# A change to a kernel

A Trainium2 kernel in Tile. Each change is traced through the code before it is run; then its result is given, and at the end why.

## The inputs

From the reference program:

~~~python
D_MODEL = 1024
BATCH = 1
SEQ = 256
DEPTH = 1
N_HEADS_A = 8
HEAD_DIM_A = 64
WIDTH_A = N_HEADS_A * HEAD_DIM_A
KV_RANK = 256
N_HEADS_IDX = 8
HEAD_DIM_IDX = 64
TOPK_MAX = 256
Q_BLOCK = 128
N_BUCKETS = 32
MAX_DISTANCE = 128
N_HEADS_M = 4
HEAD_DIM_M = 128
WIDTH_M = N_HEADS_M * HEAD_DIM_M
CONV_WIDTH = 4
CHUNK = 64
N_GROUPS = 4
EXPERTS_PER_GROUP = 4
N_EXPERTS = N_GROUPS * EXPERTS_PER_GROUP
TOP_K_EXP = 2
D_EXPERT = 512
LN_EPS = 1e-5
ALPHA = (2.0 * DEPTH) ** 0.25
BETA = (8.0 * DEPTH) ** -0.25
IN_SPLITS = (
    WIDTH_A,
    KV_RANK,
    N_HEADS_IDX * HEAD_DIM_IDX,
    HEAD_DIM_IDX,
    N_HEADS_IDX,
    2 * WIDTH_M,
    WIDTH_M,
    N_HEADS_M,
    N_HEADS_M,
    WIDTH_M,
    D_MODEL,
    D_MODEL,
)
D_IN = sum(IN_SPLITS)
kernel_name = "hybrid_dsa_mlstm_hmoe_deepnorm"
_drawn_inputs = setup_inputs
def setup_inputs(seed: int = 0) -> dict:
    key = jax.random.key(seed)
    ks = jax.random.split(key, 26)
    n = lambda k, shape, s: jax.random.normal(k, shape, jnp.float32) * s
    L = DEPTH
    return {
        "x": n(ks[0], (BATCH, SEQ, D_MODEL), 1.0),
        "w_in": n(ks[1], (L, D_MODEL, D_IN), D_MODEL ** -0.5),
        "conv_w": n(ks[2], (L, CONV_WIDTH, 2 * WIDTH_M), CONV_WIDTH ** -0.5),
        "conv_b": n(ks[3], (L, 2 * WIDTH_M), 0.02),
        "kv_norm_g": 1.0 + n(ks[4], (L, KV_RANK), 0.02),
        "w_uk": n(ks[5], (L, KV_RANK, N_HEADS_A, HEAD_DIM_A), KV_RANK ** -0.5),
        "w_uv": n(ks[6], (L, KV_RANK, N_HEADS_A, HEAD_DIM_A), KV_RANK ** -0.5),
        "rel_bias": n(ks[7], (N_BUCKETS, N_HEADS_A), 0.5),
        "b_i": n(ks[8], (L, N_HEADS_M), 0.1),
        "b_f": jnp.linspace(3.0, 6.0, N_HEADS_M, dtype=jnp.float32)[None, :] + n(ks[9], (L, N_HEADS_M), 0.1),
        "mh_norm_g": 1.0 + n(ks[10], (L, N_HEADS_M, HEAD_DIM_M), 0.02),
        "w_up_a": n(ks[11], (L, WIDTH_A, D_MODEL), WIDTH_A ** -0.5),
        "w_up_m": n(ks[12], (L, WIDTH_M, D_MODEL), WIDTH_M ** -0.5),
        "w_out": n(ks[13], (L, D_MODEL, D_MODEL), BETA * D_MODEL ** -0.5),
        "ln1_g": 1.0 + n(ks[14], (L, D_MODEL), 0.02),
        "ln1_b": n(ks[15], (L, D_MODEL), 0.02),
        "w_grp": n(ks[16], (L, D_MODEL, N_GROUPS), D_MODEL ** -0.5),
        "b_grp": n(ks[17], (L, N_GROUPS), 0.01),
        "w_rt": n(ks[18], (L, D_MODEL, N_EXPERTS), D_MODEL ** -0.5),
        "b_rt": n(ks[19], (L, N_EXPERTS), 0.01),
        "w_gate": n(ks[20], (L, N_EXPERTS, D_MODEL, D_EXPERT), D_MODEL ** -0.5),
        "w_up": n(ks[21], (L, N_EXPERTS, D_MODEL, D_EXPERT), D_MODEL ** -0.5),
        "w_down": n(ks[22], (L, N_EXPERTS, D_EXPERT, D_MODEL), BETA * D_EXPERT ** -0.5),
        "ln2_g": 1.0 + n(ks[23], (L, D_MODEL), 0.02),
        "ln2_b": n(ks[24], (L, D_MODEL), 0.02),
    }
def setup_inputs(seed=0):
    import zlib
    import numpy as np
    out = dict(_drawn_inputs(seed))
    spreads = {}
    factors = {'conv_b': 6.664,
     'kv_norm_g': 8.0,
     'b_i': 64.0,
     'mh_norm_g': 31.042,
     'b_grp': 25.476,
     'b_rt': 31.262,
     'ln2_g': 8.467,
     'ln2_b': 8.276}
    for name, (base, spread) in spreads.items():
        noise = np.random.default_rng([zlib.crc32(name.encode()), seed]).standard_normal(out[name].shape)
        drawn = base * np.exp(spread * noise) if base else spread * noise
        out[name] = jnp.asarray(drawn.astype(out[name].dtype))
    for name, factor in factors.items():
        out[name] = (out[name] * factor).astype(out[name].dtype)
    return out
~~~

## The kernel

This version passes the check below. Parts that the changes do not touch are left out, as marked.

~~~python
import math
from contextlib import ExitStack
import concourse.bass as bass
import concourse.tile as tile
from concourse import mybir
from concourse.masks import make_identity
from concourse._compat import with_exitstack
F32 = mybir.dt.float32
F32R = mybir.dt.float32r
BF16 = mybir.dt.bfloat16
I32 = mybir.dt.int32
AF = mybir.ActivationFunctionType
ALU = mybir.AluOpType
AX = mybir.AxisListType
P = 128
D = 1024
KC = D // P
S = 256
NB = S // P
TOPK = S // 4
HA = 8
HM = 4
NE = 16
NG = 4
NR = 24
CAP = 64
PLAN = ((128,), (64, 64), (32, 32, 32, 32), (32, 32, 32, 32), (32,))
ORDER = (1, 2, 0, 3, 4)
ALONE = (32,)
CUTS = ((0, 512), (512, 320), (832, 192))
LAST = ((0, 0, 1024), (1, 0, 640), (1, 640, 384))
NSTAT = 4
EPS = 1e-5
ALPHA = 2.0 ** 0.25
NEG = -3.0e38
SENT = -3.39e38
MASKED = -1.0e30
NCST = 80
SLOT = 2048
RINGS = {"raw": (2, 3, 4), "split": (6, 7, 8, 9)}
X_PLACE = 24
UPS_PLACE = 10
YP_PLACES = (13, 17)
Y_PLACE = 18
APART = 3
KEPT = (Y_PLACE,)
NWARM = 8
# ... lines 48 to 50 left out
LOADS = {'qa1': 3, 'v0': 1, 'qk0': 1, 'qk2': 1, 'o1': 1, 'ua0': 2, 'ua1': 1, 'g0': 1, 'g1': 1, 'um0': 1, 'um1': 1, 'g4': 1, 'g5': 0, 'g7': 1, 'n0': 0, 'n1': 2, 'n2': 1, 'n3': 3}
POOLED = ("q1", "qk0", "qk1", "qk2", "qk3", "qa0", "qa1")
AHEAD = 2
@with_exitstack
def tile_layer(ctx: ExitStack, tc: tile.TileContext, x, w_in, cst, rows, toep, w_uk, w_uv,
               w_up_a, w_up_m, w_out, w_router, b_router, w_gate, w_up, w_down, out):
    nc = tc.nc
    PSUM = bass.MemoryType.PSUM
    cpool = ctx.enter_context(tc.tile_pool(name="cpool", bufs=1))
    wk = ctx.enter_context(tc.tile_pool(name="wk", bufs=1))
    ring = ctx.enter_context(tc.tile_pool(name="ring", bufs=1))
    ps_acc = ctx.enter_context(tc.tile_pool(name="ps_acc", bufs=3, space=PSUM))
    ps_tp = ctx.enter_context(tc.tile_pool(name="ps_tp", bufs=2, space=PSUM))
    ps_sm = ctx.enter_context(tc.tile_pool(name="ps_sm", bufs=3, space=PSUM))
    def slot(name, i, dt=F32):
        return ring.tile([P, SLOT], dt, tag=f"s{i}", name=name)
    def slot3(name, i, k, dt=F32):
        return slot(name, i, dt).rearrange("p (k n) -> p k n", k=k)
    def after(first, *then):
        for t in then:
            tc.add_manual_dep(t.ins, first.ins.name, mybir.DependencyInfo(mybir.DependencyClass.NoSync, mybir.DependencyReason.SCHED_ONLY),
                              reason="order")
# ... lines 73 to 75 left out
    def place(kind):
        i = turn[kind]
        turn[kind] += 1
        if kind == "we" and i >= len(rings[kind]):
            i = 0
            turn[kind] = 1
            rings[kind] = tuple(p for p in rings[kind] if p not in KEPT)
        return rings[kind][i % len(rings[kind])]
    def release(*places):
        rings["we"] += places
        room[0] += len(places)
    def acc_tile(name):
        return ps_acc.tile([P, 512], F32, tag="acc", name=name)
    def tp_tile(name):
        return ps_tp.tile([P, 512], F32, tag="tp", name=name)
    def sm_tile(name):
        return ps_sm.tile([P, 512], F32, tag="sm", name=name)
# ... lines 93 to 105 left out
    def load(*a):
        loads.append(nc.sync.dma_start(*a))
        if len(loads) > 1:
            after(loads[-2], loads[-1])
# ... lines 110 to 120 left out
        for k0 in range(0, KC, kk):
# ... lines 122 to 126 left out
    def take(nm):
        load_upto(order.index(nm) + (AHEAD if len(rings["raw"]) > 2 else 1))
        return raws[nm], cols[nm][1]
    def load_upto(i):
        for m in order[:i + 1]:
            if m not in raws:
                load_piece(m)
    def was_split(nm):
        if len(rings["raw"]) == 2:
            load_upto(order.index(nm) + 2)
# ... lines 137 to 144 left out
    cst_sb = cpool.tile([P, NCST], F32, name="cst_sb")
# ... lines 146 to 154 left out
    ident = cpool.tile([P, P], F32, name="ident")
    make_identity(nc, ident)
    tiny = cpool.tile([P, 1], F32, name="tiny")
# ... lines 158 to 161 left out
    identb = cpool.tile([P, P], BF16, name="identb")
    nc.gpsimd.tensor_copy(identb, ident)
    ones = cpool.tile([P, P], F32, name="ones")
    nc.gpsimd.memset(ones, 1.0)
    nhalf = cpool.tile([P, 8], F32, name="nhalf")
    nc.gpsimd.memset(nhalf, -0.5)
    before = cpool.tile([P, P], F32, name="before")
    nc.gpsimd.memset(before, 1.0)
    nc.gpsimd.affine_select(before, before, pattern=[[1, P]], compare_op=ALU.is_gt, fill=0.0,
                            base=0, channel_multiplier=-1)
    iota1 = cpool.tile([P, P], F32, name="iota1")
    nc.gpsimd.iota(iota1, pattern=[[1, P]], base=1, channel_multiplier=0, allow_small_or_imprecise_dtypes=True)
    iotae = cpool.tile([P, NE], F32, name="iotae")
    nc.gpsimd.iota(iotae, pattern=[[1, NE]], base=0, channel_multiplier=0, allow_small_or_imprecise_dtypes=True)
    gsel = cpool.tile([NE, 4, NE], F32, name="gsel")
# ... lines 177 to 187 left out
    caps = cpool.tile([P, NE], F32, name="caps")
# ... lines 189 to 194 left out
    split_log = []
    def split(raw, k, n, prev=(), pool=False):
        t = slot("split", place("split"), F32R)
        hi = t[:, :k * n].rearrange("p (k n) -> p k n", n=n)
        lo = t[:, SLOT - k * n:].rearrange("p (k n) -> p k n", n=n)
        a = nc.scalar.copy(hi, raw)
        b = (nc.gpsimd if pool else nc.vector).tensor_tensor(lo, raw, hi.bitcast(F32), op=ALU.subtract)
        if prev:
            after(prev[0], a)
            after(prev[1], b)
        split_log.append((a, b))
        return hi, lo
    def mm3(o, ah, al, bh, bl, start, stop, then=None):
        i = nc.tensor.matmul(o, ah, bh, start=start, stop=False)
        if then is not None:
            after(then, i)
        nc.tensor.matmul(o, ah, bl, start=False, stop=False)
        return nc.tensor.matmul(o, al, bh, start=False, stop=stop)
# ... lines 213 to 217 left out
    def behind(a, d):
        if chain:
            after(chain[-1][0], a)
            after(chain[-1][1], d)
        chain.append((a, d))
    def c_part(kp, then=None):
        for kc in range(2 * kp, 2 * kp + 2):
            hi, lo = (c_parts[kc // 4][:, i, kc % 4, :] for i in range(2))
            for m in range(2):
                ms = slice(m * P, (m + 1) * P)
                mm3(ps_c[m], hi[:, ms], lo[:, ms], xh[:, kc, :], xl[:, kc, :], kc == 0, kc == KC - 1, then)
    for kp in range(KC // 2):
        pt = tp_tile(f"xt{kp}").rearrange("p (k t) -> p k t", k=2)
# ... lines 231 to 250 left out
    wtiles = {}
    def loads_in_order(units, first):
        seq = []
        for n, (key, es) in enumerate(units):
            gate_ = (n, n, key, es, 0)
            down_ = [(n - 1, n) + units[n - 1] + (2,)] if n else []
            seq += [gate_] + down_ if n % 2 else down_ + [gate_]
            seq.append((n, n, key, es, 1))
        seq.append((len(units) - 1, len(units)) + units[-1] + (2,))
        return [(key, e, wi, i, hf) for n, at, key, es, wi in seq if n >= first
                for hf in range(2) for i, e in enumerate(es)]
# ... lines 262 to 265 left out
    for ws in PLAN:
# ... lines 267 to 276 left out
        for key, e, wi, i, hf in pend[:count]:
# ... lines 278 to 299 left out
    def load_apart():
        key, e, wi, i, hf = apart
        src = (w_gate, w_up, w_down)[wi][e].rearrange("(p k) f -> p k f", p=P)
        wtiles[key, wi, i, hf] = []
        for k in range(4):
            v = wk.tile([P, 512], F32, tag=("w2", "w2b")[k // 2], name="weq", bufs=2)
            load(v, src[:, hf * 4 + k, :])
            wtiles[key, wi, i, hf].append(v)
    def used(count):
        room[0] += count
        load_experts(count)
    def ahead(nm):
        load_experts(LOADS.get(nm, 0))
    def consumed(count):
        keep = sum(p is None or p in KEPT for p in taken[gone[0]:gone[0] + count])
        gone[0] += count
        used(count - keep)
    def proj_T(nm, emit, first=None, each=None):
        raw, n = take(nm)
        ps = acc_tile("accT").rearrange("p (c t) -> p c t", c=2)
# ... lines 320 to 339 left out
        ps = acc_tile("accK").rearrange("p (b n) -> p b n", b=NB) if n <= 256 else None
        ps = [ps[:, b, :] for b in range(NB)] if ps is not None else [acc_tile("accK")[:, :n] for b in range(NB)]
# ... lines 342 to 358 left out
    rstd = cpool.tile([P, NB], F32, name="rstd")
# ... lines 360 to 365 left out
    def emit_c(ps):
        sq = wk.tile([P, 2, S], F32, tag="w2", name="sq", bufs=2)
        for c in range(2):
            i = nc.scalar.activation(sq[:, c, :], ps[c], AF.Square)
            chain.append((i, nc.vector.tensor_scalar(cn[:, c, :], ps[c], kvg[:, c:c + 1], None, op0=ALU.mult)))
        pq = sm_tile("pq")
        for b in range(NB):
            for c in range(2):
                nc.tensor.matmul(pq[:, b:b + 1], sq[:, c, b * P:(b + 1) * P], ones[:, 0:1], start=c == 0, stop=c == 1)
        nc.vector.tensor_scalar(rstd, pq[:, 0:NB], 1.0 / 256.0, EPS, op0=ALU.mult, op1=ALU.add)
        nc.gpsimd.tensor_tensor(rstd, rstd, nhalf[:, :NB], op=ALU.pow)
    emit_c(ps_c)
    widT = wk.tile([72, S], F32, tag="hT", name="widT")
    wid = cpool.tile([P, NB, 8], F32, name="wid")
    q_i = []
    def emit_q(c, ps):
        for h, (own, other) in enumerate(((lower, upper), (upper, lower))):
            q_i.append(nc.scalar.copy(qi[own, c, h, :], ps[own]))
            nc.vector.tensor_tensor(qi[other, c, h, :], ps[own], qi[own, c, h, :].bitcast(F32), op=ALU.subtract)
    def emit_kq(ps, rows):
        k = ps[lower, 1, :]
        for half in (lower, upper):
            nc.scalar.copy(ki[half, 0, :], k)
        emit_q(3, ps[:, 0, :])
        for h, half in enumerate((lower, upper)):
            nc.vector.tensor_tensor(ki[half, 1 + h, :], k, ki[lower, 0, :].bitcast(F32), op=ALU.subtract)
        nc.vector.tensor_copy(widT[64:72, :], ps[64:72, 1, :])
    proj_T("kq", emit_kq)
    rb = wk.tile([P, S], F32, tag="oh", name="rb")
    dg = wk.tile([P, S], F32, tag="w2", name="dg", bufs=2)
# ... lines 396 to 400 left out
    nc.vector.tensor_tensor(cn, cn, rb.unsqueeze(1).to_broadcast([P, 2, S]), op=ALU.mult)
# ... lines 402 to 423 left out
    for b in range(NB):
        K = (b + 1) * P
        sc = wk.tile([P, S], F32, tag="sc", name=f"sc{b}", bufs=2)[:, :K]
# ... lines 427 to 445 left out
    def select(b, between={}):
        K, sc = (b + 1) * P, scs[b]
        for i in range(TOPK // 8):
            m8 = wk.tile([P, 8], F32, tag="m8", name="m8", bufs=2)
# ... lines 450 to 453 left out
        mk = wk.tile([P, S], BF16, tag="mk", name=f"mk{b}", bufs=2)[:, :K]
# ... lines 455 to 484 left out
    def attend(b):
        K = (b + 1) * P
        nmx = wk.tile([P, HA], F32, tag="nmx", name=f"nmx{b}")
        sm = wk.tile([P, HA], F32, tag="smm", name=f"sm{b}")
        po = sm_tile(f"po{b}")
        for hq in range(2):
            L = a45[hq][:, 0:1024].rearrange("p (h k) -> p h k", h=4)[:, :, :K]
# ... lines 492 to 517 left out
        oa = wk.tile([P, 512], F32, tag="w2", name=f"oa{b}", bufs=2)
        nc.vector.tensor_tensor(oa.rearrange("p (h d) -> p h d", h=HA), po.rearrange("p (h d) -> p h d", h=HA),
                                sm.unsqueeze(2).to_broadcast([P, HA, 64]), op=ALU.mult)
        pt = tp_tile(f"oat{b}").rearrange("p (c t) -> p c t", c=4)
# ... lines 522 to 534 left out
    G = gsl[:, :HM * (S + P)].rearrange("p (h t) -> p h t", h=HM)
    mxp = wk.tile([64, S + 4], F32R, tag="w2", name="mxp", bufs=2)
# ... lines 537 to 543 left out
    def emit_v1(b, ps):
        nc.scalar.copy(vm[:, b, 2:4, :P], ps[:, :256].rearrange("p (h d) -> p h d", h=2))
        nc.scalar.copy(gif[:, b, :], ps[:, 256:264])
# ... lines 547 to 590 left out
        def emit_qk(ps, rows, i=i):
            for c2 in range(2):
                c = i * 2 + c2
                nc.scalar.activation(cq[:, c, :], ps[:, c2, :], AF.Identity, bias=convb[:, c:c + 1], scale=convw[:, c, 3:4])
            for c2 in range(2):
                c = i * 2 + c2
                for j in range(3):
                    sh = 3 - j
                    nc.vector.scalar_tensor_tensor(cq[:, c, sh:], ps[:, c2, :S - sh], convw[:, c, j:j + 1], cq[:, c, sh:],
                                                   op0=ALU.mult, op1=ALU.add)
# ... lines 601 to 617 left out
    hms = [wk.tile([P, HM, P], F32, tag="w2b", name=f"hm{b}", bufs=2) for b in range(NB)]
    def recall(b, hp):
# ... lines 620 to 626 left out
        st = wk.tile([P, 3, 2], F32, tag="st", name=f"st{b}{hp}", bufs=2)
# ... lines 628 to 635 left out
        for h2 in range(2):
            h = hp * 2 + h2
            nc.vector.scalar_tensor_tensor(hm[:, h, :], pn[:, h2, :P], st[:, 2, h2:h2 + 1], so[:, b, h * P:(h + 1) * P],
                                           op0=ALU.mult, op1=ALU.mult)
    def hm_parts(b, prev):
        hm = hms[b]
        pt = tp_tile(f"hmt{b}").rearrange("p (c t) -> p c t", c=4)
        for h in range(HM):
            after(prev, nc.tensor.transpose(pt[:, h, :], hm[:, h, :], ident))
        for h in range(HM):
            hi = hmT[:, 0, h, b * P:(b + 1) * P]
            nc.scalar.mul(hi, pt[:, h, :], mhg[:, h:h + 1])
            last = nc.vector.scalar_tensor_tensor(hmT[:, 1, h, b * P:(b + 1) * P], pt[:, h, :], mhg[:, h:h + 1], hi.bitcast(F32),
                                           op0=ALU.mult, op1=ALU.subtract)
        return last
    gbr = [wk.tile([8, P], F32, tag="mk", name="gbr", bufs=2) for _ in range(2)]
# ... lines 652 to 670 left out
    def up_a(i, ps):
        nc.scalar.copy(ups[:, 2 * i:2 * i + 2, :], ps)
    def up_m(i, ps):
        sums[i] = ps
    def gate_piece(i, first=None):
        def emit(ps, rows):
            gated[i] = wk.tile([P, 2, S], F32, tag="w2" if i < 4 else "w2b", name="gated", bufs=2)
            gated_i[i] = nc.scalar.activation(gated[i], ps, AF.Sigmoid)
        return proj_T(f"g{i}", emit, first)
    def a_chunk(i):
        ds = slice(2 * i, 2 * i + 2)
        nc.vector.tensor_tensor(ups[:, ds, :], ups[:, ds, :], gated[i], op=ALU.mult)
    def y_chunk(i):
        ds = slice(2 * i, 2 * i + 2)
        m = gated[i + 4]
        nc.vector.tensor_tensor(m, m, sums[i], op=ALU.mult)
        add_i = (nc.vector if i == 3 else nc.gpsimd).tensor_tensor(m, m, ups[:, ds, :], op=ALU.add)
        for b in range(NB):
            bs = slice(b * P, (b + 1) * P)
            nc.scalar.copy(yp[b][:, 0, ds, :], m[:, :, bs])
            nc.vector.tensor_tensor(yp[b][:, 1, ds, :], m[:, :, bs], yp[b][:, 0, ds, :].bitcast(F32), op=ALU.subtract)
        return add_i
    where, wo = {}, {}
    def out_split(i):
        raw, n = take(f"n{i}")
        where[i], wo[i] = [], []
        for k0 in (0, 4):
            if (i, k0) == (3, 4):
                rings["split"], turn["split"] = (raw_at["n2"],), 0
            where[i].append(rings["split"][turn["split"] % len(rings["split"])])
            wo[i].append(split(raw(k0, 4), 4, n))
        was_split(f"n{i}")
    def out_part(b, i, ps, kcs):
        for kc in kcs:
            hi, lo = (t[:, kc % 4, :] for t in wo[i][kc // 4])
            mm3(ps, yp[b][:, 0, kc, :], yp[b][:, 1, kc, :], hi, lo, kc == 0, kc == KC - 1)
# ... lines 707 to 720 left out
    wrs = wk.tile([P, KC, 2, NR], F32, tag="wrs", name="wrs")
# ... lines 722 to 724 left out
    br = wk.tile([1, 2, NR], F32, name="br")
# ... lines 726 to 729 left out
    nc.vector.tensor_tensor(wr, wr, ln1gT.unsqueeze(2).to_broadcast([P, KC, NR]), op=ALU.mult)
    wsum = wk.tile([P, 2, NR], F32, tag="hT", name="wsum")
# ... lines 732 to 735 left out
    rsum = wk.tile([P, 2, NR], F32, name="rsum")
    nc.vector.tensor_copy(rsum, psr)
    nc.vector.memset(rsum[:, 1, NG:8], NEG)
    mr = wk.tile([P, NB, 2, 8], F32, name="mr")
# ... lines 740 to 748 left out
    bst = wk.tile([P, NB, 3, 6], F32, name="bst")
    mv = wk.tile([P, NB, 2], F32, name="mv")
    nm = wk.tile([P, NB, 3], F32, name="nm")
    msk = wk.tile([P, NB, NE], F32, name="msk")
    cmb = wk.tile([P, NB, NE], F32, name="cmb")
    pm1 = wk.tile([P, NB, NE], F32, name="pm1")
    zTt = {}
    def z_add(b, c0, w, ps, i):
        xs = x_sb[:, b, c0:c0 + w]
        nc.vector.scalar_tensor_tensor(xs, xs, ALPHA, ps, op0=ALU.mult, op1=ALU.add)
        nc.vector.bn_stats(bst[:, b, i, :], xs)
    def z_T(b, c0, w):
        pt = tp_tile(f"zt{b}{c0}")[:, :w].rearrange("p (k t) -> p k t", t=P)
        ts = [nc.tensor.transpose(pt[:, k, :], x_sb[:, b, c0 + k * P:c0 + (k + 1) * P], ident) for k in range(w // P)]
        if (b, c0 // 512) not in zTt:
            zTt[b, c0 // 512] = wk.tile([P, 4, P], F32, tag="w2b" if b else "w2", name="zT", bufs=2)
        nc.scalar.copy(zTt[b, c0 // 512][:, c0 % 512 // P:(c0 % 512 + w) // P, :], pt)
        return ts
    def z_part(b, c0, w, ps, i):
        z_add(b, c0, w, ps, i)
        z_T(b, c0, w)
    hi_i = []
    def stats(b):
        nc.vector.bn_aggr(mv[:, b, :], bst[:, b, 0:b + 2, :])
        nc.vector.tensor_scalar(nm[:, b, 0:1], mv[:, b, 1:2], EPS, None, op0=ALU.add)
        nc.gpsimd.tensor_tensor(nm[:, b, 0:1], nm[:, b, 0:1], nhalf[:, 0:1], op=ALU.pow)
        i = nc.vector.tensor_scalar(nm[:, b, 1:2], mv[:, b, 0:1], -1.0, None, op0=ALU.mult)
        nc.vector.tensor_tensor(nm[:, b, 2:3], nm[:, b, 0:1], nm[:, b, 1:2], op=ALU.mult)
        return i
    def xhat(b, k0, k1):
        cs = slice(k0 * P, k1 * P)
        xs = xn[b, k0 // 4 * 4][:, k0 % 4 * P:(k1 - 1) % 4 * P + P]
        n_i = nc.scalar.activation(xs.rearrange("p (k q) -> p k q", k=k1 - k0), x_sb[:, b, :].rearrange("p (q k) -> p k q", k=KC)[:, k0:k1, :],
                                   AF.Identity, bias=nm[:, b, 2:3], scale=nm[:, b, 0:1])
        if hi_i:
            after(hi_i[-1], n_i)
        hi_i.append(nc.scalar.copy(x1h[:, b, cs], xs))
    def xlow(b, k0, k1):
        cs = slice(k0 * P, k1 * P)
        xs = xn[b, k0 // 4 * 4][:, k0 % 4 * P:(k1 - 1) % 4 * P + P]
        return nc.vector.tensor_tensor(x1l[:, b, cs], xs, x1h[:, b, cs].bitcast(F32), op=ALU.subtract)
    plog, routed = {}, {}
    def score(b, k0, k1):
        if k0 == 0:
            plog[b] = sm_tile(f"plog{b}")[:, :NR]
        for kc in range(k0, k1):
            i = nc.tensor.matmul(plog[b], zTt[b, kc // 4][:, kc % 4, :], wr[:, kc, :], start=kc == 0, stop=kc == KC - 1)
        return i
    def route(b, pl_i):
# ... lines 798 to 802 left out
        lg = wk.tile([P, NR], F32, tag="lg", name=f"lg{b}", bufs=2)
        t = wk.tile([P, NR], F32, tag="lgt", name=f"lgt{b}", bufs=2)
        t_i = nc.vector.scalar_tensor_tensor(t, rsum[:, 0, :], nm[:, b, 1:2], pl, op0=ALU.mult, op1=ALU.add)
        nc.vector.scalar_tensor_tensor(lg, t, nm[:, b, 0:1], rsum[:, 1, :], op0=ALU.mult, op1=ALU.add)
        gg = wk.tile([P, 8], F32, tag="gg", name=f"gg{b}", bufs=2)
# ... lines 808 to 810 left out
        el = wk.tile([P, NG, 4], F32, tag="el", name=f"el{b}", bufs=2)
        elf = el.rearrange("p g e -> p (g e)")
        nc.vector.tensor_tensor(el, lg[:, 8:24].rearrange("p (g e) -> p g e", g=NG), gg[:, 0:NG].unsqueeze(2).to_broadcast([P, NG, 4]), op=ALU.add)
        m8 = wk.tile([P, 8], F32, tag="m8", name="m8r", bufs=2)
# ... lines 815 to 824 left out
    def rank(b):
        m = msk[:, b, :]
        if b == 0:
            pp = sm_tile("ppos0")[:, :NE]
            nc.tensor.matmul(pp, before, msk[:, 0, :], start=True, stop=True)
        else:
            pp = ppos1
            nc.tensor.matmul(pp, before, msk[:, 1, :], start=False, stop=True)
        return nc.vector.scalar_tensor_tensor(pm1[:, b, :], pp, 1.0, m, op0=ALU.add, op1=ALU.mult)
    def weigh(b):
        lg, elf, m8, m = routed[b]
        sc4 = wk.tile([P, 8], F32, tag="sc4", name=f"sc4{b}", bufs=2)
        nc.vector.tensor_scalar(sc4[:, 0:1], mr[:, b, 0, 0:1], -1.0, None, op0=ALU.mult)
        nc.vector.tensor_scalar(sc4[:, 1:2], m8[:, 0:1], -1.0, None, op0=ALU.mult)
        after(hi_i[-1], nc.scalar.activation(lg[:, 0:NG], lg[:, 0:NG], AF.Exp, bias=sc4[:, 0:1], accum_out=sc4[:, 2:3]))
        nc.scalar.activation(elf, elf, AF.Exp, bias=sc4[:, 1:2])
        nc.vector.tensor_tensor(elf, elf, m, op=ALU.mult)
        nc.vector.tensor_reduce(sc4[:, 3:4], elf, AX.X, ALU.add)
        nc.vector.tensor_tensor(sc4[:, 4:5], sc4[:, 2:3], sc4[:, 3:4], op=ALU.mult)
        nc.vector.reciprocal(sc4[:, 4:5], sc4[:, 4:5])
        nc.vector.tensor_scalar(cmb[:, b, :], elf, sc4[:, 4:5], None, op0=ALU.mult)
    ps = [acc_tile("accZ") for b in range(NB)]
# ... lines 847 to 852 left out
        for kcs in ((range(6), range(6, KC)), (range(KC),))[i]:
# ... lines 854 to 860 left out
    ps = acc_tile("accZ")
# ... lines 862 to 867 left out
    ps = acc_tile("accZ")[:, :256]
# ... lines 869 to 874 left out
    xn = {(0, k0): wk.tile([P, 512], F32, tag="w2", name="xn", bufs=2) for k0 in (0, 4)}
# ... lines 876 to 883 left out
    ps = acc_tile("accZ")[:, :256]
# ... lines 885 to 900 left out
    xg = xgp.rearrange("p (k t) -> p k t", k=KC)
    xn.update({(1, k0): xgp[:, D + k0 * P:D + k0 * P + 512] for k0 in (0, 4)})
    OH = wk.tile([P, NB, 2 * P], F32R, tag="oh", name="oh")
    def first_onehot(b):
        return nc.vector.tensor_tensor(OH[:, b, :].rearrange("p (e j) -> p e j", e=NSTAT),
                                       iota1[:, :CAP].unsqueeze(1).to_broadcast([P, NSTAT, CAP]),
                                       pm1[:, b, 0:NSTAT].unsqueeze(2).to_broadcast([P, NSTAT, CAP]), op=ALU.is_equal)
    after(nm_i, first_onehot(0))
    ps_x = [(tp_tile if k < 2 else acc_tile)("pxf")[:, :2 * P] for k in range(4)]
    def first_gather(b, then=None):
        for k in range(4):
            for i, part in enumerate((x1h, x1l)):
                t = nc.tensor.matmul(ps_x[k], part[:, b, k * P:(k + 1) * P], OH[:, b, :], start=b + i == 0, stop=b + i == 2)
                if then is not None:
                    after(then, t)
                then = t
        return then
# ... lines 918 to 920 left out
    route(1, x_i)
    def runs(ws):
        o, q = [], 0
        for i, w in enumerate(ws):
            if i and ws[i - 1] == w:
                o[-1][1] += 1
            else:
                o.append([i, 1, w, q])
            q += w
        return o
    def onehot(us):
        OH = wk.tile([P, NB, 2 * P], F32R, tag="oh", name="oh")
        for u, (key, es, ws, pm, cm) in enumerate(us):
            if ws == ALONE:
                for b in range(NB):
                    nc.vector.tensor_scalar(OH[:, b, :P].rearrange("p (e j) -> p e j", e=4), iota1[:, :32].unsqueeze(1).to_broadcast([P, 4, 32]),
                                            pm[:, b, 0:1], None, op0=ALU.is_equal)
                continue
            for i, n, w, q in runs(ws):
                for b in range(NB):
                    nc.vector.tensor_tensor(OH[:, b, u * P + q:u * P + q + n * w].rearrange("p (e j) -> p e j", e=n),
                                            iota1[:, :w].unsqueeze(1).to_broadcast([P, n, w]),
                                            pm[:, b, i:i + n].unsqueeze(2).to_broadcast([P, n, w]), op=ALU.is_equal)
        return OH
    def scaled(xg, k, n, even, odd):
        return (nc.scalar.activation(xg[:, k, :n], even, AF.Identity, bias=ln1bq[:, k:k + 1], scale=ln1gq[:, k:k + 1]),
                nc.vector.tensor_scalar(xg[:, k + 1, :n], odd, ln1gq[:, k + 1:k + 2], ln1bq[:, k + 1:k + 2], op0=ALU.mult, op1=ALU.add))
    def gather(OH, n, kcs=range(KC), xg=xg):
        for k0 in kcs[::2]:
            ps = tp_tile("pxg").rearrange("p (k t) -> p k t", k=2)
            for k in range(2):
                for i, (b, part) in enumerate(((0, x1h), (0, x1l), (1, x1h), (1, x1l))):
                    nc.tensor.matmul(ps[:, k, :n], part[:, b, (k0 + k) * P:(k0 + k + 1) * P], OH[:, b, :n],
                                            start=i == 0, stop=i == 3)
            xg_i, _ = scaled(xg, k0, n, ps[:, 0, :n], ps[:, 1, :n])
        return xg_i
    def slots(unit):
        q, least = 0, min(unit[2])
        for i, w in enumerate(unit[2]):
            for t in range(q, q + w, least):
                yield i, slice(t, t + least), {"tile_position": (0, t)} if least < 64 else {}
            q += w
    def back(OH, u, unit):
        cm = unit[4]
        us = slice(u * P, (u + 1) * P)
        pt = tp_tile("poht")
        for b in range(NB):
            nc.tensor.transpose(pt[:, b * P:(b + 1) * P], OH[:, b, us].bitcast(F32), ident)
        OHT = wk.tile([P, S], F32R, tag="sc", name="oht", bufs=2)
        nc.scalar.copy(OHT, pt[:, :S])
        pc = sm_tile("pcw")
        for b in range(NB):
            nc.tensor.matmul(pc[:, 0:len(unit[1])], OH[:, b, us].bitcast(F32), cm[:, b, :], start=b == 0, stop=b == 1)
        cw = wk.tile([P, 1], F32, tag="cw", name="cw", bufs=2)
        for i, ss, _ in ((0, slice(0, P), {}),) if unit[2] == ALONE else slots(unit):
            nc.vector.tensor_copy(cw[ss, :], pc[ss, i:i + 1])
        return OHT, cw
    def product_alone(unit, wi):
        pp = acc_tile("pp")
        for hf in range(2):
            for k in range(4):
                t = slice(k * 32, k * 32 + 32)
                nc.tensor.matmul(pp[t, :], xga[:, hf * 4 + k, :], wtiles[unit[0], wi, 0, hf][k], start=hf == 0, stop=hf == 1,
                                 tile_position=(0, k * 32))
            consumed(1)
        return pp
    def product(ps, unit, wi, u, halves=range(2)):
        for hf in halves:
            for kc in range(hf * 4, hf * 4 + 4):
                for i, ss, kw in slots(unit):
                    last = nc.tensor.matmul(ps[ss, :], xg[:, kc, u * P + ss.start:u * P + ss.stop], wtiles[unit[0], wi, i, hf][kc % 4],
                                            start=kc == 0, stop=kc == KC - 1, **kw)
            consumed(len(unit[1]))
        return last
    def gate(unit, u, psg=None):
        if unit[2] == ALONE:
            part = wk.tile([P, 512], F32, tag="w2", name="part", bufs=2)
            nc.scalar.copy(part, product_alone(unit, 0))
            psg = acc_tile("psg")
            nc.tensor.matmul(psg, fold, part, start=True, stop=True)
        elif psg is None:
            psg = acc_tile("psg")
            product(psg, unit, 0, u)
        sg = wk.tile([P, 512], F32, tag="w2", name="sg", bufs=2)
        nc.scalar.activation(sg, psg, AF.Silu)
        return sg
    def up_h(unit, u, sg, cw):
        if unit[2] == ALONE:
            psu = product_alone(unit, 1)
        else:
            psu = acc_tile("psu")
            product(psu, unit, 1, u)
        h = wk.tile([P, 4, P], F32, tag="w2b", name="h", bufs=2)
        nc.vector.scalar_tensor_tensor(h.rearrange("p j q -> p q j"), psu.rearrange("p (q j) -> p q j", j=4), cw[:, 0:1],
                                       sg.rearrange("p (q j) -> p q j", j=4), op0=ALU.mult, op1=ALU.mult)
        return h
    def hidden_T(h, alone=False):
        pt = tp_tile("pht").rearrange("p (j t) -> p j t", j=4)
        for j in range(4):
            if alone:
                nc.tensor.matmul(pt[:, j, :], h[:, j, :], fold, start=True, stop=True)
            else:
                nc.tensor.transpose(pt[:, j, :], h[:, j, :], ident)
        hT = wk.tile([P, 4, P], F32, tag="hT", name="hT")
        nc.scalar.copy(hT, pt)
        return hT
    def down_part(unit, hT, y, c0, n):
        nh, o = divmod(c0, 512)
        first = None
        psd = acc_tile("psd")[:, :n]
        for j in range(4):
            t = slice(j * 32, j * 32 + 32)
            i = nc.tensor.matmul(psd[t, :], hT[:, j, t], wtiles[unit[0], 2, 0, nh][j][:, o:o + n], start=True, stop=True, tile_position=(0, j * 32))
            first = first or i
        nc.scalar.copy(y[:, c0:c0 + n], psd)
        return first, i
    def y_parts(y, psd, c0, n):
        ys = slice(c0, c0 + n)
        nc.scalar.copy(y[:, 0, ys], psd)
        nc.vector.tensor_tensor(y[:, 1, ys], psd, y[:, 0, ys].bitcast(F32), op=ALU.subtract)
    def combine_part(y, OHT, b, c0, n):
        ys = slice(c0, c0 + n)
        pc = sm_tile("pcomb")[:, :n]
        parts = [(OHT[:, b * P:(b + 1) * P], y[:, i, ys]) for i in range(2)] if len(y.shape) == 3 else [(OHT[:, b * P:(b + 1) * P].bitcast(F32), y[:, ys])]
        i = [nc.tensor.matmul(pc, o, v, start=i == 0, stop=i == len(parts) - 1) for i, (o, v) in enumerate(parts)]
        nc.vector.tensor_tensor(acc[:, b, ys], acc[:, b, ys], pc, op=ALU.add)
        return i
    def y_tile():
        return slot("y", Y_PLACE, F32R).rearrange("p (i n) -> p i n", i=2)
    def down(unit, h):
        hT, y = hidden_T(h), y_tile()
        psd = [acc_tile("psd") for _ in range(2)]
        for hf in range(2):
            for nh in range(2):
                for j in range(hf * 2, hf * 2 + 2):
                    for i, ss, kw in slots(unit):
                        nc.tensor.matmul(psd[nh][ss, :], hT[:, j, ss], wtiles[unit[0], 2, i, hf][j % 2][:, nh * 512:nh * 512 + 512],
                                         start=j == 0, stop=j == 3, **kw)
                if hf:
                    y_parts(y, psd[nh], nh * 512, 512)
            consumed(len(unit[1]))
        return y
    def combine(y, OHT):
        for nh in range(2):
            for b in range(NB):
                combine_part(y, OHT, b, nh * 512, 512)
    first = [("u0", (0, 1), (CAP, CAP), pm1[:, :, 0:2], cmb[:, :, 0:2]), ("u1", (2, 3), (CAP, CAP), pm1[:, :, 2:4], cmb[:, :, 2:4])]
    oh_i = first_onehot(1)
    after(oh_i, xlow(1, 2, 4))
# ... lines 1070 to 1072 left out
    psg0 = acc_tile("psg")
    psg_i = product(psg0, first[0], 0, 0, (0,))
    crow = wk.tile([P, NE], F32, name="crow")
# ... lines 1076 to 1081 left out
    pmx = wk.tile([NE, 4, NE], F32, name="pmx")
    ccol = wk.tile([NE, 4], F32, name="ccol")
# ... lines 1084 to 1093 left out
    eid = wk.tile([1, NE], I32, name="eid")
    eid_i = nc.vector.tensor_copy(eid, pid[0:1, 0:NE])
    eidf = wk.tile([1, NE], F32, name="eidf")
# ... lines 1097 to 1105 left out
    gbp = wk.tile([64, S + 8], F32R, tag="wrs", name="gbp")
# ... lines 1107 to 1121 left out
    def beyond():
        assert not pend
        n_more = nc.values_load(nex[0:1, 0:1], min_val=0, max_val=2 * NE, skip_runtime_bounds_check_because="a sum of counts")
        item = wk.tile([P, 1], F32, tag="nmx", name="item")
        nc.gpsimd.memset(item, 0.0)
        with tc.If(n_more > 0):
            with tc.For_i(0, n_more, 1):
                sel, t = (wk.tile([P, NE], F32, tag="el", name=f"more{i}", bufs=2) for i in range(2))
                pmx2 = wk.tile([P, NB, 2, NE], F32, tag="mk", name="pmx2", bufs=2)
                pick = wk.tile([P, NB, 2, 1], F32, tag="gg", name="pick", bufs=2)
                base = wk.tile([P, 1], F32, tag="sc4", name="base", bufs=2)
                mid = wk.tile([1, 2], F32, tag="lg", name="mid", bufs=2)
                midi = wk.tile([1, 1], I32, tag="lgt", name="midi", bufs=2)
                nc.vector.tensor_scalar(t, since, item[:, 0:1], None, op0=ALU.is_le)
                nc.vector.scalar_tensor_tensor(sel, upto, item[:, 0:1], t, op0=ALU.is_gt, op1=ALU.mult)
                nc.vector.tensor_scalar(t, since, item[:, 0:1], -float(P), op0=ALU.subtract, op1=ALU.mult)
                nc.vector.tensor_tensor(t, t, caps, op=ALU.add)
                nc.vector.tensor_tensor(t, t, sel, op=ALU.mult)
                nc.vector.tensor_reduce(base, t, AX.X, ALU.add)
                nc.vector.tensor_tensor(t[0:1, :], eidf, sel[0:1, :], op=ALU.mult)
                nc.vector.tensor_reduce(mid[:, 0:1], t[0:1, :], AX.X, ALU.add)
                nc.vector.tensor_copy(midi, mid[:, 0:1])
                for b in range(NB):
                    for i in range(2):
                        nc.vector.tensor_tensor(pmx2[:, b, i, :], pmP[:, b, i, :], sel, op=ALU.mult)
                nc.vector.tensor_reduce(pick.rearrange("p b i e -> p (b i e)"), pmx2.rearrange("p b i e -> p (b i) e"), AX.X, ALU.add)
                nc.vector.tensor_scalar(pick[:, :, 0, 0], pick[:, :, 0, 0], base[:, 0:1], None, op0=ALU.subtract)
                e_more = nc.values_load(midi[0:1, 0:1], engines=[mybir.EngineType.SP], min_val=0, max_val=NE - 1,
                                        skip_runtime_bounds_check_because="an expert")
                unit = ("more", (e_more,), (P,), pick[:, :, 0, :], pick[:, :, 1, :])
                pend.extend(("more", e_more, wi, 0, hf) for wi in range(3) for hf in range(2))
                room[0] = len(pend)
                load_experts(len(pend))
                OH = onehot([unit])
                gather(OH, P)
                OHT, cw = back(OH, 0, unit)
                y = down(unit, up_h(unit, 0, gate(unit, 0), cw))
                combine(y, OHT)
                nc.vector.tensor_scalar(item, item, 1.0, None, op0=ALU.add)
    units = list(first)
    prev = waits = None
    NUNITS = 2 + len(groups)
    for n, unit in enumerate(units):
        if waits:
            if unit[2] == ALONE:
                combine(*waits)
                beyond()
            OH = onehot(units[n:n + 2])
            if unit[2] != ALONE:
                combine(*waits)
        OHT, cw = back(OH, n % 2, unit)
        if waits and unit[2] == ALONE:
            gather(OH, 32, xg=xga)
        if waits:
            y = down(*prev[:2])
            if unit[2] != ALONE:
                gather(OH, 2 * P)
        sg = gate(unit, n % 2, psg0 if n == 0 else None)
        if prev and n % 2:
            y = down(*prev[:2])
        h = up_h(unit, n % 2, sg, cw)
        if n == 0:
            ptp = tp_tile("ptpm").rearrange("p (i t) -> p i t", i=2)
            pmT = wk.tile([NE, 2, S], F32, tag="hT", name="pmT")
            for b in range(NB):
                nc.tensor.transpose(ptp[0:NE, 0, b * P:(b + 1) * P], pm1[:, b, :], ident)
                nc.tensor.transpose(ptp[0:NE, 1, b * P:(b + 1) * P], cmb[:, b, :], ident)
            nc.vector.tensor_copy(pmT, ptp[0:NE])
            pmP = wk.tile([P, NB, 2, NE], F32, name="pmP")
            ppm = sm_tile("ppm")[:, :NB * 2 * NE].rearrange("p (b i e) -> p b i e", b=NB, i=2)
            for b in range(NB):
                for i in range(2):
                    nc.tensor.matmul(ppm[:, b, i, :], pmT[:, i, b * P:(b + 1) * P], perm, start=True, stop=True)
            nc.vector.tensor_copy(pmP, ppm)
            ext = wk.tile([P, 4, NE], F32, name="ext")
            over, blocks, upto, since = (ext[:, i, :] for i in range(4))
            cnt_b = wk.tile([NE, P], F32, tag="mk", name="cnt_b", bufs=2)
# ... lines 1199 to 1204 left out
            nc.vector.tensor_tensor_scan(upto, blocks, blocks, 0.0, op0=ALU.add, op1=ALU.bypass)
            nc.vector.tensor_tensor(since, upto, blocks, op=ALU.subtract)
            nex = wk.tile([1, 1], I32, name="nex")
            nc.vector.tensor_copy(nex, upto[0:1, NE - 1:NE])
            for q, k, ws in groups:
                units.append((f"u{q}", tuple(regs[e] for e in range(q, q + k)), ws, pmP[:, :, 0, q:q + k], pmP[:, :, 1, q:q + k]))
            for nh in range(2):
                ns = slice(nh * 512, nh * 512 + 512)
                for i in range(2):
                    pgb = (sm_tile if i else tp_tile)("pgb")
                    for k in range(2):
                        r = i * 4 + nh * 2 + k
                        nc.tensor.matmul(pgb[:, k * S:(k + 1) * S], pick8[:, r:r + 1].to_broadcast([64, P]), gbs, start=True, stop=True)
                    for b in range(NB):
                        if i == 0:
# ... lines 1220 to 1222 left out
            fold_xg = wk.tile([P, P + KC * 32], F32, tag="wrs", name="fold_xg")
            fold = fold_xg[:, :P]
            xga = fold_xg[:, P:].rearrange("p (k t) -> p k t", k=KC)
            nc.vector.tensor_reduce(fold[:, 0:32], ident.rearrange("p (i s) -> p s i", i=4), AX.X, ALU.add)
            nc.vector.tensor_copy(fold[:, 32:].rearrange("p (i s) -> p i s", i=3), fold[:, 0:32].unsqueeze(1).to_broadcast([P, 3, 32]))
        waits = (y, prev[2]) if n % 2 and n + 1 < NUNITS else None
        if prev and not waits:
            combine(y, prev[2])
        prev = (unit, h, OHT)
    bst2 = wk.tile([P, NB, len(CUTS), 6], F32, name="bst2")
    def moments(b, i):
        c0, n = CUTS[i]
        nc.vector.bn_stats(bst2[:, b, i, :], acc[:, b, c0:c0 + n])
    unit, h, OHT = prev
    hT, y = hidden_T(h, True), slot("y", Y_PLACE)[:, :D]
    tail = []
    def last_part(i):
        tail.append(down_part(unit, hT, y, *CUTS[i]))
        if len(tail) > 1:
            after(tail[-2][-1], tail[-1][0])
    for i in range(len(CUTS)):
        if i == 0:
            last_part(0)
        if i + 1 < len(CUTS):
            last_part(i + 1)
        for b in range(NB):
# ... lines 1249 to 1299 left out
def kernel(**inputs):
# ... lines 1301 to 1305 left out
    for name, a in _layout(inputs).items():
        a = _np.ascontiguousarray(a)
        arrays[f"in_{name}_dram"] = a
        args[name] = nc.dram_tensor(f"in_{name}_dram", a.shape, mybir.dt.from_np(a.dtype), kind="ExternalInput").ap()
    args["out"] = nc.dram_tensor("out_dram", (S, D), F32, kind="ExternalOutput").ap()
# ... lines 1311 to 1315 left out
~~~

## The check

Each version is built for the chip and then run in the instruction-level simulator with its race detector on. The run must end, and the outputs must be finite and agree with the reference within bounds. A version can fail by a data race, a semaphore race, a deadlock, NaN or inf, wrong values, a read of memory that it has not written, or a refusal by the build. The simulator fills memory that was never written with NaN and refuses most reads of bytes that still belong to an earlier tile. Tile gives a tile its slot at its first write; tiles of one tag take their slots in the order in which the code first writes them, while other ready work may be reordered; a deadlock over slots is found when the kernel is built.

## Change 1, to the kernel above

~~~diff
--- before.py
+++ after.py
@@ -24,9 +24,9 @@
 NG = 4
 NR = 24
 CAP = 64
-PLAN = ((128,), (64, 64), (32, 32, 32, 32), (32, 32, 32, 32), (32,))
+PLAN = ((128,), (64, 64), (32, 32, 32, 32), (32, 32, 32), (32, 32))
 ORDER = (1, 2, 0, 3, 4)
-ALONE = (32,)
+PAIR = (32, 32)
 CUTS = ((0, 512), (512, 320), (832, 192))
 LAST = ((0, 0, 1024), (1, 0, 640), (1, 640, 384))
 NSTAT = 4
@@ -931,10 +931,11 @@
     def onehot(us):
         OH = wk.tile([P, NB, 2 * P], F32R, tag="oh", name="oh")
         for u, (key, es, ws, pm, cm) in enumerate(us):
-            if ws == ALONE:
+            if ws == PAIR:
                 for b in range(NB):
-                    nc.vector.tensor_scalar(OH[:, b, :P].rearrange("p (e j) -> p e j", e=4), iota1[:, :32].unsqueeze(1).to_broadcast([P, 4, 32]),
-                                            pm[:, b, 0:1], None, op0=ALU.is_equal)
+                    for i in range(2):
+                        nc.vector.tensor_scalar(OH[:, b, i * 64:i * 64 + 64].rearrange("p (e j) -> p e j", e=2),
+                                                iota1[:, :32].unsqueeze(1).to_broadcast([P, 2, 32]), pm[:, b, i:i + 1], None, op0=ALU.is_equal)
                 continue
             for i, n, w, q in runs(ws):
                 for b in range(NB):
@@ -945,12 +946,14 @@
     def scaled(xg, k, n, even, odd):
         return (nc.scalar.activation(xg[:, k, :n], even, AF.Identity, bias=ln1bq[:, k:k + 1], scale=ln1gq[:, k:k + 1]),
                 nc.vector.tensor_scalar(xg[:, k + 1, :n], odd, ln1gq[:, k + 1:k + 2], ln1bq[:, k + 1:k + 2], op0=ALU.mult, op1=ALU.add))
-    def gather(OH, n, kcs=range(KC), xg=xg):
+    def gather(OH, n, kcs=range(KC), twice=False):
+        def of(b):
+            return OH[:, b, :2 * n].rearrange("p (e i j) -> p e i j", e=2, i=2)[:, :, 0, :] if twice else OH[:, b, :n]
         for k0 in kcs[::2]:
             ps = tp_tile("pxg").rearrange("p (k t) -> p k t", k=2)
             for k in range(2):
                 for i, (b, part) in enumerate(((0, x1h), (0, x1l), (1, x1h), (1, x1l))):
-                    nc.tensor.matmul(ps[:, k, :n], part[:, b, (k0 + k) * P:(k0 + k + 1) * P], OH[:, b, :n],
+                    nc.tensor.matmul(ps[:, k, :n], part[:, b, (k0 + k) * P:(k0 + k + 1) * P], of(b),
                                             start=i == 0, stop=i == 3)
             xg_i, _ = scaled(xg, k0, n, ps[:, 0, :n], ps[:, 1, :n])
         return xg_i
@@ -960,29 +963,33 @@
             for t in range(q, q + w, least):
                 yield i, slice(t, t + least), {"tile_position": (0, t)} if least < 64 else {}
             q += w
+    def rows_of(unit):
+        return P if unit[2] == PAIR else sum(unit[2])
     def back(OH, u, unit):
-        cm = unit[4]
-        us = slice(u * P, (u + 1) * P)
+        cm, r = unit[4], rows_of(unit)
+        us = slice(u * P, u * P + r)
         pt = tp_tile("poht")
         for b in range(NB):
-            nc.tensor.transpose(pt[:, b * P:(b + 1) * P], OH[:, b, us].bitcast(F32), ident)
-        OHT = wk.tile([P, S], F32R, tag="sc", name="oht", bufs=2)
-        nc.scalar.copy(OHT, pt[:, :S])
+            nc.tensor.transpose(pt[:r, b * P:(b + 1) * P], OH[:, b, us].bitcast(F32), ident)
+        OHT = wk.tile([P, S], F32R, tag="sc", name="oht", bufs=2)[:r]
+        nc.scalar.copy(OHT, pt[:r, :S])
         pc = sm_tile("pcw")
         for b in range(NB):
-            nc.tensor.matmul(pc[:, 0:len(unit[1])], OH[:, b, us].bitcast(F32), cm[:, b, :], start=b == 0, stop=b == 1)
+            nc.tensor.matmul(pc[:r, 0:len(unit[1])], OH[:, b, us].bitcast(F32), cm[:, b, :], start=b == 0, stop=b == 1)
         cw = wk.tile([P, 1], F32, tag="cw", name="cw", bufs=2)
-        for i, ss, _ in ((0, slice(0, P), {}),) if unit[2] == ALONE else slots(unit):
+        for i, ss, _ in [(i, slice(i * 64, i * 64 + 64), {}) for i in range(2)] if unit[2] == PAIR else slots(unit):
             nc.vector.tensor_copy(cw[ss, :], pc[ss, i:i + 1])
         return OHT, cw
-    def product_alone(unit, wi):
+    def product_pair(unit, wi):
         pp = acc_tile("pp")
         for hf in range(2):
-            for k in range(4):
-                t = slice(k * 32, k * 32 + 32)
-                nc.tensor.matmul(pp[t, :], xga[:, hf * 4 + k, :], wtiles[unit[0], wi, 0, hf][k], start=hf == 0, stop=hf == 1,
-                                 tile_position=(0, k * 32))
-            consumed(1)
+            for k in range(0, 4, 2):
+                for i in range(2):
+                    for r in range(2):
+                        t = i * 64 + r * 32
+                        nc.tensor.matmul(pp[t:t + 32, :], xg[:, hf * 4 + k + r, i * 32:i * 32 + 32], wtiles[unit[0], wi, i, hf][k + r],
+                                         start=hf * 4 + k == 0, stop=hf * 4 + k == 6, tile_position=(0, t))
+            consumed(2)
         return pp
     def product(ps, unit, wi, u, halves=range(2)):
         for hf in halves:
@@ -993,51 +1000,57 @@
             consumed(len(unit[1]))
         return last
     def gate(unit, u, psg=None):
-        if unit[2] == ALONE:
+        if unit[2] == PAIR:
             part = wk.tile([P, 512], F32, tag="w2", name="part", bufs=2)
-            nc.scalar.copy(part, product_alone(unit, 0))
+            nc.scalar.copy(part, product_pair(unit, 0))
             psg = acc_tile("psg")
             nc.tensor.matmul(psg, fold, part, start=True, stop=True)
         elif psg is None:
             psg = acc_tile("psg")
             product(psg, unit, 0, u)
-        sg = wk.tile([P, 512], F32, tag="w2", name="sg", bufs=2)
-        nc.scalar.activation(sg, psg, AF.Silu)
+        sg = wk.tile([P, 512], F32, tag="w2", name="sg", bufs=2)[:rows_of(unit)]
+        nc.scalar.activation(sg, psg[:rows_of(unit)], AF.Silu)
         return sg
     def up_h(unit, u, sg, cw):
-        if unit[2] == ALONE:
-            psu = product_alone(unit, 1)
+        if unit[2] == PAIR:
+            psu = product_pair(unit, 1)
         else:
             psu = acc_tile("psu")
             product(psu, unit, 1, u)
-        h = wk.tile([P, 4, P], F32, tag="w2b", name="h", bufs=2)
-        nc.vector.scalar_tensor_tensor(h.rearrange("p j q -> p q j"), psu.rearrange("p (q j) -> p q j", j=4), cw[:, 0:1],
+        r = rows_of(unit)
+        h = wk.tile([P, 4, P], F32, tag="w2b", name="h", bufs=2)[:r]
+        nc.vector.scalar_tensor_tensor(h.rearrange("p j q -> p q j"), psu[:r].rearrange("p (q j) -> p q j", j=4), cw[:r, 0:1],
                                        sg.rearrange("p (q j) -> p q j", j=4), op0=ALU.mult, op1=ALU.mult)
         return h
-    def hidden_T(h, alone=False):
-        pt = tp_tile("pht").rearrange("p (j t) -> p j t", j=4)
+    def hidden_T(h, pair=False):
+        r = h.shape[0]
+        pt = tp_tile("pht").rearrange("p (j t) -> p j t", j=4)[:, :, :r]
         for j in range(4):
-            if alone:
+            if pair:
                 nc.tensor.matmul(pt[:, j, :], h[:, j, :], fold, start=True, stop=True)
             else:
-                nc.tensor.transpose(pt[:, j, :], h[:, j, :], ident)
-        hT = wk.tile([P, 4, P], F32, tag="hT", name="hT")
+                nc.tensor.transpose(pt[:, j, :], h[:, j, :], ident[:r, :r])
+        hT = wk.tile([P, 4, P], F32, tag="hT", name="hT")[:, :, :r]
         nc.scalar.copy(hT, pt)
         return hT
     def down_part(unit, hT, y, c0, n):
         nh, o = divmod(c0, 512)
         first = None
         psd = acc_tile("psd")[:, :n]
-        for j in range(4):
-            t = slice(j * 32, j * 32 + 32)
-            i = nc.tensor.matmul(psd[t, :], hT[:, j, t], wtiles[unit[0], 2, 0, nh][j][:, o:o + n], start=True, stop=True, tile_position=(0, j * 32))
-            first = first or i
+        for j in range(0, 4, 2):
+            for e in range(2):
+                for r in range(2):
+                    q = e * 64 + r * 32
+                    i = nc.tensor.matmul(psd[q:q + 32, :], hT[:, j + r, q:q + 32], wtiles[unit[0], 2, e, nh][j + r][:, o:o + n],
+                                         start=j == 0, stop=j == 2, tile_position=(0, q))
+                    first = first or i
         nc.scalar.copy(y[:, c0:c0 + n], psd)
         return first, i
     def y_parts(y, psd, c0, n):
         ys = slice(c0, c0 + n)
-        nc.scalar.copy(y[:, 0, ys], psd)
-        nc.vector.tensor_tensor(y[:, 1, ys], psd, y[:, 0, ys].bitcast(F32), op=ALU.subtract)
+        r = y.shape[0]
+        nc.scalar.copy(y[:, 0, ys], psd[:r])
+        nc.vector.tensor_tensor(y[:, 1, ys], psd[:r], y[:, 0, ys].bitcast(F32), op=ALU.subtract)
     def combine_part(y, OHT, b, c0, n):
         ys = slice(c0, c0 + n)
         pc = sm_tile("pcomb")[:, :n]
@@ -1048,7 +1061,7 @@
     def y_tile():
         return slot("y", Y_PLACE, F32R).rearrange("p (i n) -> p i n", i=2)
     def down(unit, h):
-        hT, y = hidden_T(h), y_tile()
+        hT, y = hidden_T(h), y_tile()[:rows_of(unit)]
         psd = [acc_tile("psd") for _ in range(2)]
         for hf in range(2):
             for nh in range(2):
@@ -1163,19 +1176,19 @@
     NUNITS = 2 + len(groups)
     for n, unit in enumerate(units):
         if waits:
-            if unit[2] == ALONE:
+            if unit[2] == PAIR:
                 combine(*waits)
+                combine(down(*prev[:2]), prev[2])
                 beyond()
             OH = onehot(units[n:n + 2])
-            if unit[2] != ALONE:
+            if unit[2] != PAIR:
                 combine(*waits)
         OHT, cw = back(OH, n % 2, unit)
-        if waits and unit[2] == ALONE:
-            gather(OH, 32, xg=xga)
-        if waits:
+        if waits and unit[2] == PAIR:
+            gather(OH, 64, twice=True)
+        elif waits:
             y = down(*prev[:2])
-            if unit[2] != ALONE:
-                gather(OH, 2 * P)
+            gather(OH, P + rows_of(units[n + 1]))
         sg = gate(unit, n % 2, psg0 if n == 0 else None)
         if prev and n % 2:
             y = down(*prev[:2])
@@ -1220,13 +1233,12 @@
                             nc.vector.scalar_tensor_tensor(acc[:, b, ns], acc[:, b, ns], ALPHA, pgb, op0=ALU.mult, op1=ALU.mult)
                         else:
                             nc.vector.scalar_tensor_tensor(acc[:, b, ns], pgb, ALPHA, acc[:, b, ns], op0=ALU.mult, op1=ALU.add)
-            fold_xg = wk.tile([P, P + KC * 32], F32, tag="wrs", name="fold_xg")
-            fold = fold_xg[:, :P]
-            xga = fold_xg[:, P:].rearrange("p (k t) -> p k t", k=KC)
-            nc.vector.tensor_reduce(fold[:, 0:32], ident.rearrange("p (i s) -> p s i", i=4), AX.X, ALU.add)
-            nc.vector.tensor_copy(fold[:, 32:].rearrange("p (i s) -> p i s", i=3), fold[:, 0:32].unsqueeze(1).to_broadcast([P, 3, 32]))
+            fold = wk.tile([P, P], F32, tag="wrs", name="fold")
+            fv, iv = (t.rearrange("p (e r j) -> p e r j", e=2, r=2) for t in (fold, ident))
+            for r in range(2):
+                nc.vector.tensor_tensor(fv[:, :, r, :], iv[:, :, 0, :], iv[:, :, 1, :], op=ALU.add)
         waits = (y, prev[2]) if n % 2 and n + 1 < NUNITS else None
-        if prev and not waits:
+        if prev and not waits and unit[2] != PAIR:
             combine(y, prev[2])
         prev = (unit, h, OHT)
     bst2 = wk.tile([P, NB, len(CUTS), 6], F32, name="bst2")
~~~

### Trace

1. The hunks, in order.
- `PLAN`: the last two groups become `(32, 32, 32)` and `(32, 32)`; `ALONE` becomes `PAIR`. The expert count stays 1+2+4+3+2 = 12.
- `onehot`: for `PAIR`, columns `i*64:i*64+64` of `OH` (tag "oh") hold expert i twice.
- `gather`: loses `xg=`, gains `twice`, a strided view of `OH` as moving operand; always writes `xg`.
- `rows_of`, `back`: `pt` ("tp"), `OHT` ("sc") and `pc` ("sm") cut to r rows.
- `product_pair`: reads `xg`, writes `pp` ("acc") by quadrant, `consumed(2)`.
- `gate`, `up_h`, `hidden_T`: `sg` ("w2"), `h` ("w2b"), `hT` cut to r; `ident[:r, :r]`.
- `down_part`: two-step accumulation per quadrant of `psd`.
- `y_parts`, `down`: `y` (slot `Y_PLACE`) cut to r rows.
- Main loop: for `PAIR`, `down` and `combine` of the previous unit move before `beyond()`.
- `fold`: a `[P, P]` tile under "wrs"; `xga` is gone; the closing `combine` is skipped for `PAIR`.

2. Unit order. `NUNITS` = 7. The lines that build `groups` from `PLAN` and `ORDER` (262 to 299, with `load_experts`) are left out. `ORDER = (1, 2, 0, 3, 4)` applied to `PLAN` gives n=2 (64,64), n=3 (32×4), n=4 (128,), n=5 (32,32,32), n=6 `PAIR`. `rows_of` is 128 for every unit except n=5, which has 96. `waits` is set at n=1, 3, 5, since n+1 < 7.

3. Is every unit combined once?
- n=4: `combine(*waits)` serves u2, `y = down(u3)`, `gather(OH, 128+96)`, and the closing `combine(y, prev[2])` serves u3.
- n=5: `y = down(u4)`, and `waits` = (y, OHT4).
- n=6: `combine(*waits)` serves u4 and `combine(down(*prev[:2]), prev[2])` serves u5; the closing combine is skipped by `unit[2] != PAIR`. The tail serves u6.
Seven units give seven combines.

4. The 96-row unit: is anything unwritten read? At n=4 `onehot` writes `OH` columns 0:128 (u4) and 128:224 (`runs` gives [0,3,32,0]). `gather` reads `OH[:, b, :224]`, and `back` at n=5 reads `us` = 128:224. `product` reads `xg` columns 128:224, which `scaled` wrote with n=224. `slots` yields rows 0:32, 32:64, 64:96, so `psg`, `psu`, `psd` and `cw` are written on 0:96, and the readers use `psg[:96]`, `psu[:r]`, `cw[:r]`, `psd[:r]`. `hidden_T` transposes [96,128] into `pt[:, j, :96]` with a 96×96 identity. `combine_part` contracts `OHT[:96]` with `y[:96]`. Each read lies inside a write.

5. Operand legality there. All cut operands start at partition 0; both SBUF inputs of `up_h` (`cw`, `sg`) start in quadrant 0, with one PSUM tensor input. The `back` matmul has stationary [128,96] and output on partitions 0:96, a column position of 0. Each `pc` group opens with `start=b == 0`.

6. The pair's layout. Slot index is e·64 + i·32 + j. `of(b)` takes `OH[:, b, :128]` as (e,i,j) at i=0: columns 0:32 and 64:96, 64 in all, matching `ps[:, k, :64]`. Dim 0 stays the partition dim and the step of 64 elements lies inside the 512-element row. So `xg[:, kc, 0:32]` is expert 0 and `32:64` expert 1, which `product_pair` reads as `i * 32:i * 32 + 32`. `cw` rows 0:64 take `pc[:, 0]` and rows 64:128 take `pc[:, 1]`, matching the doubled one-hot.

7. `product_pair` by hand. Quadrant t = i·64 + r·32 receives chunks hf·4+k+r: r=0 gets 0, 2, 4, 6 and r=1 gets 1, 3, 5, 7, each with weight `[k + r]` of half hf, the same chunk. `start` holds at hf·4+k = 0 and `stop` at 6, for all four quadrants. Do four open groups in one bank clear each other? The Trainium skill, PSUM — Partial Sum Buffer, states that a starting matmul clears bits only on the quadrants it writes, and that groups in different quadrants are independent. Its warning concerns different row tiles in one bank; all these have row position 0.

8. `fold`. `fv[p, e, r, j]` = `ident[p, e,0,j]` + `ident[p, e,1,j]`, so it is 1 where p shares e and j. Both r are written, covering 128 columns. `psg = fold.T @ part` gives every row the full gate sum of its expert. `h` = partial up × cw × silu(gate), and `hidden_T(h, True)` contracts with `fold`, adding the two partials, which is linear. In `down_part` quadrant q=(e,r) sums chunks r and 2+r; `OHT` holds both copies, so the combine adds all four. The arithmetic agrees.

9. Tile slots around `beyond()`. Before the change OHT5 and h5 were live across the loop. Now `down(u5)` and its combine consume h5, OHT5 and the `y` slot first, so fewer "sc" and "w2b" slots are held. "sc": OHT4 and OHT5 fill two bufs at n=5 and both are read before the loop's `oht`. The `y` slot: u4's combine precedes `down(u5)` in code. "acc" has 3 bufs; the pair's `pp`, `psg`, `pp` each have a reader written directly after. No cycle shows. `fold` shrinks from 384 to 128 columns.

10. Shared `xg`. The pair's gather now writes `xg[:, :, :64]`, in the code after u5's products and the loop's `gather(OH, P)`; the accesses that overlap this write go through one tile, so Tile orders those, and the write precedes `product_pair`; u5's products read columns 128:224, which share no bytes with it.

11. Weight availability at n=6. `down(u5)` now runs before `beyond()`, which has `assert not pend`. It needs u5's six down halves in `wtiles` before `gate(u6)`. In `loads_in_order`, even n gives `down_ + [gate_]`, so for n=6 the order is down(u5), gate(u6), up(u6), down(u6), which matches the use. After `down(u5)` calls `consumed(3)` twice, 12 halves of u6 remain to be resident: 3 matrices × 2 halves × 2 experts. Before the change the resident set at `beyond()` was 8 halves of down(u5) plus 6 of u6, 14 in all. The need falls from 14 to 12.

12. The loop's own loads. `beyond` extends `pend` by 6 and calls `load_experts(6)` while u6's 12 halves are held and read only after the loop. Before, 14 were held across it. If `place("we")` handed the loop a slot still holding a u6 half, the release would wait on a reader after the loop. Which places it takes is set in the left-out `load_experts`, so this stays open; the printed counts show less pressure.

13. `load_apart` uses "w2" and "w2b" tiles for the item `apart` (`APART = 3`); its selection and call site are left out. The tail's `consumed` calls, if any, are also left out.

14. Weighing. No printed line gives a fault: shapes, accumulation flags, fold and combine counts agree. The open risks are the ring bookkeeping (a build assertion or slot deadlock), then builder acceptance of the strided F32R moving operand, on which the Trainium skill does not say. The riskiest new access is the 96-row unit's read of `OH` and `xg` columns 128:224, closed by `gather(OH, P + rows_of(units[n + 1]))` and `us = slice(u * P, u * P + r)`. The forecast is a pass.

Verdict before the run: it passes the check (chance of passing: 66 in 100).

### Result

The version passed the check. It also gave the right result on a Trainium2 chip.

## Why change 1 passed

A near version read memory that it had not written, or went out of bounds:

~~~text
RuntimeError: Attempt to read data for sbuf tensor oh_3416 (id: 326) accessed memory that's potentially conflicting with
  - oh_3079 (line 932, id: 281)
~~~

From that version to this one:

~~~diff
--- before.py
+++ after.py
@@ -1189,5 +1189,5 @@
         elif waits:
             y = down(*prev[:2])
-            gather(OH, 2 * P)
+            gather(OH, P + rows_of(units[n + 1]))
         sg = gate(unit, n % 2, psg0 if n == 0 else None)
         if prev and n % 2:
~~~

The new `PLAN` has a unit, `(32, 32, 32)`, that fills 96 of 128 slots. When it is second in `onehot(units[n:n + 2])`, `OH` is written on columns 0:128 and 128:224 of each `b`; the 32 columns 224:256 stay unwritten. `OH` has tag "oh" in `wk` with `bufs=1`, so those bytes still hold the previous `oh` tile.

The line that keeps it right is `gather(OH, P + rows_of(units[n + 1]))`: n is 128 + 96 = 224, so `OH[:, b, :n]` ends where the writes end. `back` stops there too, through `us = slice(u * P, u * P + r)`.

The near version kept `gather(OH, 2 * P)` and read 0:256. Its message shows `oh_3416` read in conflict with `oh_3079`, an earlier tile of the same name; the reader is the matmul in `gather`: the message does not name it, but the one line that differs changes no other read of `OH`. The rule is the simulator's, seen in the message: it refuses most reads of bytes that still belong to an earlier tile. In the original kernel `2 * P` was safe because the widths of every unit gathered by that call summed to 128.

The near version on a chip is not run; the stale columns would feed only `xg` columns 224:256, which `product` does not read for that unit.

The trace in hindsight. The forecast was right. Step 4 decided it: it matched the `onehot` writes, 0:128 and 128:224, against the reads of `gather` and `back`. Step 14 named that read as the riskiest, with its closing line.

Step 2 inferred the unit order from `ORDER` with the `groups` lines left out; the near version's message fits it. Steps 11 to 13 rested on the left-out `load_experts` and `apart` lines, and step 10 on the left-out allocation of `xgp`. The result settles the open doubts for these inputs: no build assertion or slot deadlock arose, and the strided `F32R` moving operand was accepted and gave the right result on the chip.

To carry over. When a change makes a group narrower than the fixed width of its tile, compare every later read of that tile with the columns actually written. A constant such as `2 * P` left in a reader reaches bytes of the previous tile under the same tag, and the simulator refuses most such reads.
